# A change to a kernel

A Trainium2 kernel in Tile for eight cores. Each change is traced through the code before it is run; then its result is given, and at the end why.

## The inputs

From the reference program:

~~~python
D_MODEL = 1024
BATCH = 1
SEQ = 1024
DEPTH = 1
D_FF = 2816
CONV_K = 4
CHUNK = 64
EPS = 1e-6
GDN_HEADS = 8
GDN_HEAD_DIM = 128
GDN_W = GDN_HEADS * GDN_HEAD_DIM
SSM_HEADS = 16
SSM_HEAD_DIM = 64
SSM_GROUPS = 2
SSM_STATE = 128
SSM_W = SSM_HEADS * SSM_HEAD_DIM
SSM_BC_W = 2 * SSM_GROUPS * SSM_STATE
MIX_W = GDN_W + SSM_W
IN_W = 4 * GDN_W + 2 * GDN_HEADS + 2 * SSM_W + SSM_BC_W + SSM_HEADS
DT_MIN = 0.001
DT_MAX = 0.1
A_MIN = 1.0
A_MAX = 16.0
kernel_name = "hybrid_gdn_mamba2_macaron"
_drawn_inputs = setup_float32
def setup_float32(seed: int = 0) -> dict:
    key = jax.random.key(0)
    ks = jax.random.split(key, 23)
    f32 = jnp.float32
    def dense(k, shape, fan_in):
        return jax.random.normal(k, shape, f32) * (fan_in ** -0.5)
    def gain(k, shape):
        return 1.0 + 0.02 * jax.random.normal(k, shape, f32)
    def dt_bias(k, n):
        dt = jnp.exp(jax.random.uniform(k, (DEPTH, n), f32, math.log(DT_MIN), math.log(DT_MAX)))
        return dt + jnp.log(-jnp.expm1(-dt))
    def a_log(k, n):
        return jnp.log(jax.random.uniform(k, (DEPTH, n), f32, A_MIN, A_MAX))
    return {
        "x": jax.random.normal(ks[0], (BATCH, SEQ, D_MODEL), f32),
        "ffn1_norm": gain(ks[1], (DEPTH, D_MODEL)),
        "ffn1_w_gate": dense(ks[2], (DEPTH, D_MODEL, D_FF), D_MODEL),
        "ffn1_w_up": dense(ks[3], (DEPTH, D_MODEL, D_FF), D_MODEL),
        "ffn1_w_down": dense(ks[4], (DEPTH, D_FF, D_MODEL), D_FF),
        "mix_norm": gain(ks[5], (DEPTH, D_MODEL)),
        "w_in": dense(ks[6], (DEPTH, D_MODEL, IN_W), D_MODEL),
        "gdn_conv_w": dense(ks[7], (DEPTH, CONV_K, 3 * GDN_W), CONV_K),
        "gdn_a_log": a_log(ks[8], GDN_HEADS),
        "gdn_dt_bias": dt_bias(ks[9], GDN_HEADS),
        "gdn_norm_w": gain(ks[10], (DEPTH, GDN_HEAD_DIM)),
        "ssm_conv_w": dense(ks[11], (DEPTH, CONV_K, SSM_W + SSM_BC_W), CONV_K),
        "ssm_conv_b": 0.02 * jax.random.normal(ks[12], (DEPTH, SSM_W + SSM_BC_W), f32),
        "ssm_a_log": a_log(ks[13], SSM_HEADS),
        "ssm_dt_bias": dt_bias(ks[14], SSM_HEADS),
        "ssm_d": 1.0 + 0.1 * jax.random.normal(ks[15], (DEPTH, SSM_HEADS), f32),
        "ssm_norm_w": gain(ks[16], (DEPTH, SSM_W)),
        "w_out": dense(ks[17], (DEPTH, MIX_W, D_MODEL), MIX_W),
        "ffn2_norm": gain(ks[18], (DEPTH, D_MODEL)),
        "ffn2_w_gate": dense(ks[19], (DEPTH, D_MODEL, D_FF), D_MODEL),
        "ffn2_w_up": dense(ks[20], (DEPTH, D_MODEL, D_FF), D_MODEL),
        "ffn2_w_down": dense(ks[21], (DEPTH, D_FF, D_MODEL), D_FF),
        "final_norm": gain(ks[22], (D_MODEL,)),
    }
def setup_float32(seed=0):
    import zlib
    import numpy as np
    out = dict(_drawn_inputs(seed))
    spreads = {}
    factors = {'ffn1_norm': 5.068,
     'mix_norm': 2.769,
     'gdn_norm_w': 53.665,
     'ssm_conv_b': 19.326,
     'ssm_norm_w': 119.6,
     'ffn2_norm': 28.744,
     'final_norm': 22.579,
     'ssm_d': 39.44}
    for name, (base, spread) in spreads.items():
        noise = np.random.default_rng([zlib.crc32(name.encode()), seed]).standard_normal(out[name].shape)
        drawn = base * np.exp(spread * noise) if base else spread * noise
        out[name] = jnp.asarray(drawn.astype(out[name].dtype))
    for name, factor in factors.items():
        out[name] = (out[name] * factor).astype(out[name].dtype)
    return out
def setup_inputs():
    return {k: jnp.asarray(v).astype(jnp.bfloat16) for k, v in setup_float32(0).items()}
~~~

## The kernel

This version passes the check below. Parts that the changes do not touch are left out, as marked.

~~~python
import numpy as np
import ml_dtypes
from concourse import mybir
import concourse.bass as bass
BF = mybir.dt.bfloat16
F32 = mybir.dt.float32
I32 = mybir.dt.int32
AF = mybir.ActivationFunctionType
ALU = mybir.AluOpType
EPS = 1e-6
RG = [list(range(8))]
ALLC = ("core_a", "core_b", "hbm")
NEG = -1.0e9
def input_shard_spec():
    return {
        "ffn1_w_gate": (None, None, ALLC),
        "ffn1_w_up": (None, None, ALLC),
        "ffn2_w_gate": (None, None, ALLC),
        "ffn2_w_up": (None, None, ALLC),
    }
def _constants():
    i = np.arange(128)
    ident = np.eye(128, dtype=np.float32)
# ... lines 24 to 28 left out
    cols = [ident, ones, epsr, np.tile(maskneg, (1, 4))]
    for lev in range(7):
# ... lines 31 to 35 left out
    sel = np.zeros((128, 12), np.float32)
# ... lines 37 to 43 left out
def kernel(tc, ins, outs):
    nc = tc.nc
    V, S, T, G, Y = nc.vector, nc.scalar, nc.tensor, nc.gpsimd, nc.sync
# ... lines 47 to 51 left out
    with tc.sbuf_pool(name="w", bufs=1) as W, tc.sbuf_pool(name="t", bufs=1) as P, \
            tc.psum_pool(name="mm", bufs=4) as PM, tc.psum_pool(name="chain", bufs=2) as PC:
        ca = W.tile([128, 384], BF, name="ca")
        cb = W.tile([128, cb_np.shape[1] - 384], BF, name="cb")
        cf = W.tile([128, 256], F32, name="cf")
        ident, ones, epsr = ca[:, 0:128], ca[:, 128:256], ca[0:2, 256:384]
        mneg4 = cb[:, 0:512]
        lmask = [cb[:, 512 + 128 * l:640 + 128 * l] for l in range(7)]
        lm0T = cb[:, 1408:1536]
        sel0, nsel0 = 1536, 1548
        triu_f, ones_f = cf[:, 0:128], cf[:, 128:256]
        prow1 = W.tile([8, 128], BF, name="prow1")
        prow = W.tile([128, 128], BF, name="prow")
        srow = W.tile([1, 16], BF, name="srow")
        xh = [W.tile([128, 4, 1024], BF, name=f"x{i}", tag=f"x{i}") for i in range(2)]
        x = [xh[i // 4][:, i % 4, :] for i in range(8)]
        xo = W.tile([128, 1024], BF, name="xo", tag="xo")
        wgu1 = W.tile([128, 2, 8, 352], BF, name="wgu1", tag="wgu")
        win = W.tile([128, 8, 8, 128], BF, name="win", tag="win")
        wab = W.tile([128, 8, 4], BF, name="wab")
        wd1 = [W.tile([128, n, 1024], BF, name=f"wd1{n}", tag=f"wd{n}") for n in (18, 6)]
        V.memset(srow[:], 0.0)
        S.dma_start(out=ca[:], in_=cb_dram[:, 0:384])
        S.dma_start(out=prow1[:], in_=ins["ffn1_norm"][0].rearrange("(r c) -> r c", c=128))
# ... lines 76 to 84 left out
        def load_wd(wd, src):
            v = src[0].rearrange("(r f) d -> r f d", f=352)
            for r0, r1 in ((0, 3), (3, 6), (6, 8)):
                t, o = (wd[0], 3 * r0) if r0 < 6 else (wd[1], 0)
                for m, n in ((0, 128), (1, 128), (2, 96)):
                    Y.dma_start(out=t[0:n, o:o + 3 * (r1 - r0), :].rearrange("p (r m) d -> p r m d", m=3)[:, :, m, :],
                                in_=v[r0:r1, 128 * m:128 * m + n, :].rearrange("r p d -> p r d"))
# ... lines 92 to 94 left out
        Y.dma_start(out=cf[:], in_=cf_dram[:, :])
        Y.dma_start(out=cb[:], in_=cb_dram[:, 384:])
        wv = ins["w_in"][0].rearrange("(k p) c -> p k c", p=128)
        offs = [pid * 128 + 1024, pid * 128, pid * 128 + 2048, grp * 128 + 6160, grp * 128 + 6416,
# ... lines 99 to 103 left out
        pc = W.tile([128, 72], F32, name="pc")
        sb4 = W.tile([128, 8], F32, name="sb4")
        pw1 = PC.tile([128, 8], BF, name="pw1", tag="ch0")
        T.transpose(pw1[:], prow1[:], ident[0:8, 0:8])
        V.tensor_copy(pc[:, 28:36], pw1[:])
        def rsqrt(dst, src, scale, bias, shape):
            u = src
            if (scale, bias) != (1.0, 0.0):
                u_ = P.tile(shape, F32, name="nu", tag=f"nu{shape[-1]}")
                V.tensor_scalar(u_[:], src, scale, bias, op0=ALU.mult, op1=ALU.add)
                u = u_[:]
            y = P.tile(shape, F32, name="ny", tag=f"ny{shape[-1]}")
            q = P.tile(shape, F32, name="nq", tag=f"nq{shape[-1]}")
# ... lines 117 to 121 left out
        epst = W.tile([128, 1], F32, name="epst")
        V.memset(epst[:], EPS)
        def order(i, befores):
            for b_ in befores:
                tc.add_manual_dep(i.ins, b_.ins.name, dep, reason="group activation tables")
            return i
        EXPSET = "natural_log_exp_and_others"
        def expset(befores):
            return order(S.preload_act_table_set(EXPSET), befores)
        def rsqrt_act(dst, src, scale, shape, pre_, bias=None):
            u = P.tile(shape, F32, name="nu", tag=f"nu{shape[-1]}")
            order(S.activation(u[:], src, AF.Ln, bias=epst[0:shape[0], 0:1] if bias is None else bias, scale=scale), [pre_])
            return order(S.activation(dst, u[:], AF.Exp, scale=-0.5), [pre_])
        hT1 = [W.tile([128, 8, 512], BF, name=f"hT1{i}", tag=f"hA{i}") for i in range(2)]
        ssq = W.tile([128, 16], F32, name="ssq")
        junk = W.tile([128, 1024], BF, name="junk", tag="hr1")
        hacts = []
        pre0 = expset([])
        def head(c):
            tp = PM.tile([128, 8, 128], BF, name="tp", tag="mm")
            tr = [T.transpose(tp[:, k, :], x[c][:, k * 128:(k + 1) * 128], ident) for k in range(8)]
            dst = hT1[c // 4][:, :, (c % 4) * 128:(c % 4 + 1) * 128]
            V.tensor_tensor(dst[:, 0:6], tp[:, 0:6], pc[:, 28:34].unsqueeze(2).broadcast_to([128, 6, 128]), op=ALU.mult)
            for k in (6, 7):
                S.activation(dst[:, k], tp[:, k], AF.Copy, scale=pc[:, 28 + k:29 + k])
            return tr[0], tr[-1]
        def heads(*cs_):
            r = [head(c) for c in cs_]
            return r[0][0], r[-1][1]
        def row_scale(h):
# ... lines 152 to 154 left out
            if h == 0:
                hacts.append(rsqrt_act(rs, ssq[:, 4 * h:4 * h + 4], 1.0 / 1024, [128, 4], pre0))
            else:
                rsqrt(rs, ssq[:, 4 * h:4 * h + 4], 1.0 / 1024, EPS, [128, 4])
            hl = P.tile([128, 2, 4], BF, name="hl")
# ... lines 160 to 162 left out
            for i in range(2):
                d_ = P.tile([128, 4, 128], BF, name="dd", tag="b1", bufs=4)
                V.tensor_tensor(d_[:], ident.unsqueeze(1).broadcast_to([128, 4, 128]),
                                hl[:, i].unsqueeze(2).broadcast_to([128, 4, 128]), op=ALU.mult)
                dd.append(d_)
            R = PC.tile([128, 512], F32, name="R", tag=f"ch{h}")
            mm = [T.matmul(R[:], lhsT=ones, rhs=dd[i][:].rearrange("p a b -> p (a b)"), start=(i == 0), stop=(i == 1)) for i in range(2)]
            Rsb = P.tile([128, 512], F32, name="Rsb", tag="xn", bufs=3)
            S.copy(Rsb[:], R[:])
            return Rsb, mm
        heads(0, 1, 2, 3)
        silus, mms, acts, hidws = [], [], [], []
        def gate_up(h, wgu, rhs, hid, hooks={}, R=None, ps=None):
            after = []
            def group(acc, w, k0, n, u):
                nonlocal after
                for k in range(8):
                    mm = T.matmul(acc[0:n], lhsT=wgu[:, w, k, k0:k0 + n], rhs=rhs(k), start=(k == 0), stop=(k == 7))
                    order(mm, after)
                    after = []
                mms.append(mm)
                if u in hooks:
                    first, last = hooks[u]()
                    order(first, [mm])
                    after = [last]
            for m, n in ((0, 128), (1, 128), (2, 96)):
                pg = (PC if ps else PM).tile([128, 512], F32, name="pg", tag=ps or "mm")
                group(pg, 0, m * 128, n, 2 * m)
                sg = P.tile([128, 512], BF, name="sg", tag="b1", bufs=4)
                gin = pg
                if R is not None:
                    gin = P.tile([128, 512], F32, name="gin", tag="f2", bufs=3)
# ... lines 195 to 198 left out
                pu = (PC if ps else PM).tile([128, 512], F32, name="pu", tag=ps or "mm")
# ... lines 200 to 203 left out
        def r4(ap):
            return ap.rearrange("p (c l) -> p c l", l=128)
        def xchg(dst, src, kind):
            n = len(dst.shape)
            with tc.collective(replica_groups=RG, shared_outs=[dst], sems=1) as cc:
                (r,) = cc.sems
                if kind == "a2a":
                    inc = cc.remote_dma_broadcast_einops(dst, src, remote_sem=r, rearrange="R p S f -> S p R f")
                else:
                    inc = cc.remote_dma_broadcast_einops(dst, src, remote_sem=r, repeat="R p f -> S p R f")
                cc.wait_inc(r, inc, acquire=[dst])
        def gate_up_x(h, wgu, rhs, nm, hooks={}, R=None, ps=None):
            hid = W.tile([128, 8, 3, 64], BF, name=f"hid{h}", tag=f"hid{h}")
            G.memset(hid[96:128, :, 2, :], 0.0)
            hidws.append(gate_up(h, wgu, rhs, hid, hooks, R, ps))
            hr = W.tile([128, 8, 192], BF, name=f"hr{nm}{h}", tag=f"hr{h}")
            xchg(hr[:], hid[:].rearrange("p s m j -> p s (m j)"), "a2a")
            return hr
        def down(h, wd, hr, res, hooks={}, t0=0, nt=64, tail=0):
            w_ = 4 if tail else 8
            pd = [PM.tile([128, w_, nt], F32, name="pd", tag="mm") for _ in range(8 // w_)]
            kts = [(r, m, n) for r in range(8) for m, n in ((0, 128), (1, 128), (2, 96))]
            after = []
            def kt(i, cbks):
                r, m, n = kts[i]
                t, o = wd[r]
                for cbk in cbks:
                    mm = T.matmul(pd[cbk // w_][:, cbk % w_, :], lhsT=t[0:n, o + m, cbk * 128:(cbk + 1) * 128], rhs=hr[0:n, r, m * 64 + t0:m * 64 + t0 + nt],
                                  start=(i == 0 and cbk % w_ == 0), stop=(i == 23), skip_group_check=True)
                    order(mm, after)
                    after[:] = []
                return mm
            for i in range(24 - tail):
                mm = kt(i, range(8))
                if i in hooks:
                    first, last = hooks[i]()
                    order(first, [mm])
                    after = [last]
            for hf in ((range(0, 4), range(4, 8)) if tail else ()):
                for i in range(24 - tail, 24):
                    kt(i, hf)
            xn = P.tile([128, 8, nt], F32, name="xn", tag="xn", bufs=3)
            for sl, p_ in zip(halves(tail), pd):
                V.scalar_tensor_tensor(xn[:, sl], p_[:], 0.5, res[:, sl], op0=ALU.mult, op1=ALU.add)
            return xn
        def halves(tail):
            return (slice(0, 4), slice(4, 8)) if tail else (slice(0, 8),)
        def norm_a(xn, wcol):
            sq = P.tile([128, 8, 64], BF, name="sq", tag="b1", bufs=4)
            S.activation(sq[:], xn[:], AF.Square, scale=1.0 / 32)
            xw = P.tile([128, 8, 64], F32, name="xw", tag="f2", bufs=3)
            V.tensor_tensor(xw[:], xn[:], pc[:, wcol:wcol + 8].unsqueeze(2).broadcast_to([128, 8, 64]), op=ALU.mult)
            return sq, xw
        def norm_b(h, sq, xw, pre_=None):
            pn = PC.tile([128, 64], F32, name="pn", tag=f"ch{h}")
            mm = [T.matmul(pn[:], lhsT=ones[0:2, :], rhs=epsr[:, 0:64], start=True, stop=False)]
            mm += [T.matmul(pn[:], lhsT=ones, rhs=sq[:, k, :], start=False, stop=(k == 7)) for k in range(8)]
            rs = P.tile([128, 64], F32, name="rs")
            if pre_ is None:
                rsqrt(rs[:], pn[:], 1.0, 0.0, [128, 64])
            else:
                acts.append(rsqrt_act(rs[:], pn[:], 1.0, [128, 64], pre_, 0.0))
            hn = P.tile([128, 8, 64], BF, name="hn", tag="b1", bufs=4)
            w = V.tensor_tensor(hn[:], xw[:], rs[:].unsqueeze(1).broadcast_to([128, 8, 64]), op=ALU.mult)
            return hn, w, mm[0], mm[-1]
        def gather(hn, nm, tag):
            hg = W.tile([128, 8, 512], BF, name=nm, tag=tag)
            xchg(hg[:], hn[:].rearrange("p k j -> p (k j)"), "ag")
            return hg
        Rs = [[], []]
        def scale_hook(h):
            R, mm = row_scale(h)
            Rs[h].append(R)
            return mm[0], mm[-1]
        hr = [gate_up_x(0, wgu1, (lambda k: hT1[0][:, k, :]), "a",
                        {0: lambda: scale_hook(0), 1: lambda: heads(4, 5), 2: lambda: heads(6, 7)}, Rs[0])]
        pg_ = G.snap(G.partition_id())
        gg_ = G.snap(pg_ // 4)
# ... lines 282 to 298 left out
        G.dma_start(out=srow[:, 5:7], in_=ins["ssm_a_log"][:, bass.ds(pg_ * 2, 2)])
        hr.append(gate_up_x(1, wgu1, (lambda k: hT1[1][:, k, :]), "a", {0: lambda: scale_hook(1)}, Rs[1]))
        for d_ in wl[3:]:
            tc.add_manual_dep(d_.ins, hidws[1].ins.name, sdep, reason="weights after the exchange")
        xT = W.tile([128, 8, 128], F32, name="xT")
        tp = PM.tile([128, 8, 128], BF, name="tp", tag="mm")
        for k in range(8):
            order(T.transpose(tp[:, k, :], xo[:, k * 128:(k + 1) * 128], ident), mms[-1:])
        S.copy(xT[:], tp[:])
        tps = PC.tile([128, 72], BF, name="tps", tag="ch0")
        order(T.transpose(tps[:, 0:68], prow[0:68, :], ident[0:68, 0:68]), mms[-1:])
        V.tensor_copy(pc[:, 0:28], tps[:, 0:28])
        V.tensor_copy(pc[:, 36:68], tps[:, 36:68])
        bps = PC.tile([128, 12], F32, name="bps", tag="ch1")
        order(T.matmul(bps[:, 0:8], lhsT=ones[0:1, :], rhs=srow[:, 0:8], start=True, stop=True), mms[-1:])
        for t in range(2):
            order(T.matmul(bps[t * 64:(t + 1) * 64, 8:9], lhsT=srow[:, 8 + t:9 + t].broadcast_to([1, 64]), rhs=ones[0:1, 0:1],
                           start=True, stop=True), mms[-1:])
        V.tensor_copy(sb4[:], bps[:, 0:8])
        V.tensor_copy(pc[:, 68:69], bps[:, 8:9])
        dg = W.tile([128, 24, 128], BF, name="dg")
        for j in (4, 5, 6, 7, 8, 9, 10, 11, 0, 1, 2, 3, *range(12, 24)):
            V.tensor_scalar(dg[:, j, :], ident, pc[:, j:j + 1], None, op0=ALU.mult)
        x1, hg = [], []
        pre1 = expset(silus)
        negA = W.tile([128, 3], F32, name="negA")
        order(S.activation(negA[:], sb4[:, 4:7], AF.Exp), [pre1])
        V.tensor_scalar(negA[:], negA[:], -1.0, None, op0=ALU.mult)
        wds = [(wd1[0], 3 * r) if r < 6 else (wd1[1], 3 * r - 18) for r in range(8)]
        x1.append(down(0, wds, hr[0], xT[:, :, 0:64]))
        nh0 = norm_a(x1[0], 36)
        def hook0():
            hn, _, first, last = norm_b(0, *nh0, pre1)
            hg.append(gather(hn, "hg0", "x0"))
            return first, last
        x1.append(down(1, wds, hr[1], xT[:, :, 64:128], {5: hook0}))
        nh1 = norm_a(x1[1], 36)
        def ch(h, shape, dt, name):
            return PC.tile(shape, dt, name=name, tag=f"ch{h}")
# ... lines 338 to 340 left out
        def decays(h, pre_, fill=()):
            ex = exps[h]
            def E(*a, **k):
                i = S.activation(*a, **k)
                ex.append(order(i, [pre_]))
                return i
            pab = ch(h, [128, 4, 4], F32, "pab")
            for r in range(8):
                for k in range(8):
# ... lines 350 to 353 left out
            tt = P.tile([128, 4, 4], F32, name=f"tt{h}")
            V.tensor_tensor(tt[:], pab[:], sb4[:, 0:4].unsqueeze(1).broadcast_to([128, 4, 4]), op=ALU.add)
            na = P.tile([128, 4, 4], F32, name=f"na{h}")
            V.scalar_tensor_tensor(na[:], tt[:], -1.0, tt[:], op0=ALU.mult, op1=ALU.min)
            E(na[:], na[:], AF.Exp)
            E(na[:], na[:], AF.Ln, bias=1.0)
            sp = W.tile([128, 4, 4], F32, name=f"sp{h}")
            V.scalar_tensor_tensor(sp[:], tt[:], 0.0, na[:], op0=ALU.max, op1=ALU.add)
            gg = P.tile([128, 4, 3], F32, name=f"gg{h}")
            V.tensor_tensor(gg[:], sp[:, :, 0:3], negA[:].unsqueeze(1).broadcast_to([128, 4, 3]), op=ALU.mult)
            pcs = ch(h, [128, 2, 4, 3], F32, "pcs")
            order(T.matmul(pcs[:, 0], lhsT=triu_f, rhs=gg[:], start=True, stop=True), [f[1] for f in fill[:1]])
            T.matmul(pcs[:, 1], lhsT=ones_f, rhs=gg[:], start=True, stop=True)
            gc = W.tile([128, 4, 3], F32, name=f"gc{h}")
            V.tensor_copy(gc[:], pcs[:, 0])
            spl = P.tile([128, 4, 3, 3], BF, name=f"spl{h}")
            rem = P.tile([128, 4, 3], F32, name=f"rem{h}")
            V.tensor_copy(spl[:, :, :, 0], gc[:])
            V.tensor_tensor(rem[:], gc[:], spl[:, :, :, 0], op=ALU.subtract)
            V.tensor_copy(spl[:, :, :, 1], rem[:])
            V.tensor_tensor(rem[:], rem[:], spl[:, :, :, 1], op=ALU.subtract)
            V.tensor_copy(spl[:, :, :, 2], rem[:])
            ptr = ch(h, [128, 128], BF, "ptr")
            order(T.transpose(ptr[0:36, :], spl[:].rearrange("p a b c -> p (a b c)"), ident), [f[1] for f in fill[1:]])
            gr = P.tile([128, 128], BF, name=f"gr{h}")
            V.tensor_copy(gr[0:36], ptr[0:36])
            bt = P.tile([128, 4, 1], F32, name=f"bt{h}")
            V.tensor_tensor(bt[:], tt[:, :, 3:4], sp[:, :, 3:4], op=ALU.subtract)
            beta = W.tile([128, 4, 1], F32, name=f"beta{h}")
            E(beta[:], bt[:], AF.Exp)
            de = W.tile([128, 4, 3], F32, name=f"de{h}")
            V.tensor_tensor(de[:], pcs[:, 1], gc[:], op=ALU.subtract)
            E(de[:], de[:], AF.Exp)
            et = W.tile([128, 4, 3], F32, name=f"et{h}")
            E(et[:], pcs[:, 1], AF.Exp)
            eg = W.tile([128, 4, 1], F32, name=f"eg{h}")
            E(eg[:], gc[:, :, 0:1], AF.Exp)
            xe = W.tile([128, 4, 2], F32, name=f"xe{h}")
            V.tensor_tensor(xe[:], sp[:, :, 1:3], de[:, :, 1:3], op=ALU.mult)
            d = dict(sp=sp, beta=beta, de=de, et=et, eg=eg, xe=xe, er=[], D=[])
            def mat(q):
                pr = ch(h, [128, 4, 128], F32, "pr") if q == 0 else PM.tile([128, 4, 128], F32, name="pr", tag="mm")
                T.matmul(pr[:].rearrange("p a b -> p (a b)"), lhsT=ident, rhs=mneg4, start=True, stop=False,
                         skip_group_check=True)
                for c in range(4):
                    s_ = sel0 + c * 3 + q
                    T.matmul(pr[:, c, :], lhsT=cb[0:36, s_:s_ + 1].broadcast_to([36, 128]), rhs=gr[0:36, :],
                             start=False, stop=False, skip_group_check=True)
                T.matmul(pr[:].rearrange("p a b -> p (a b)"), lhsT=gr[0:36, :], rhs=cb[0:36, nsel0 + 512 * q:nsel0 + 512 * q + 512],
                         start=False, stop=True, skip_group_check=True)
                D = W.tile([128, 4, 128], BF, name=f"D{h}{q}")
                E(D[:], pr[:], AF.Exp)
                d["D"].append(D)
            def row(q):
                pe = PM.tile([128, 4, 128], F32, name="pe", tag="mm")
                for c in range(4):
                    s_ = sel0 + c * 3 + q
                    T.matmul(pe[:, c, :], lhsT=cb[0:36, s_:s_ + 1].broadcast_to([36, 128]), rhs=gr[0:36, :],
                             start=True, stop=True)
                e = W.tile([128, 4, 128], BF, name=f"er{h}{q}")
                E(e[:], pe[:], AF.Exp)
                d["er"].append(e)
            mat(0)
            d["rest"] = lambda: (mat(1), mat(2), row(0), row(1), row(2))
            return d
        halo = W.tile([128, 6, 4], BF, name="halo")
        V.memset(halo[:], 0.0)
        crow = [4, 0, 8, 16, 20, 12]
        onv = [(), ()]
        brow = [None, None, None, 25, 26, 24]
        scr = [None, None]
        dec = [None, None]
        def ip_a(h, m, befores=(), mid=None, eng=None, after=()):
            pi = PM.tile([128, 512], F32, name="pi", tag="mm")
            mm = [T.matmul(pi[:], lhsT=win[:, m, k, :], rhs=hg[h][:, :, k * 64:(k + 1) * 64], start=(k == 0), stop=(k == 7)) for k in range(8)]
            if mid is not None:
                order(mid(), [mm[-1]])
            if m >= 6:
                return mm[0], mm[-1], order(S.activation(scr[h][:, m, :], pi[:], AF.Silu), befores)
            pre = P.tile([128, 515], BF, name="pre", bufs=5)
            V.tensor_copy(pre[:, 0:3], halo[:, m, 0:3])
            if eng is None:
                order(S.copy(pre[:, 3:515], pi[:]), after)
            else:
                V.tensor_copy(pre[:, 3:515], pi[:])
            if h == 0:
                V.tensor_copy(halo[:, m, 0:3], pre[:, 512:515])
            return mm[0], mm[-1], pre
        def ip_b(h, m, pre, befores):
            if m in onv[h]:
                w = [pc[:, crow[m] + j:crow[m] + j + 1] for j in range(4)]
# ... lines 445 to 451 left out
                V.tensor_tensor(t[0], t[0], t[2], op=ALU.add)
                return order(S.activation(scr[h][:, m, :], t[0], AF.Silu, bias=pc[:, brow[m]:brow[m] + 1]), befores)
            pcv = PM.tile([128, 512], F32, name="pcv", tag="mm")
            for j in range(4):
                T.matmul(pcv[:], lhsT=dg[:, crow[m] + j, :], rhs=pre[:, j:j + 512], start=(j == 0), stop=(j == 3))
            bias = {} if brow[m] is None else dict(bias=pc[:, brow[m]:brow[m] + 1])
            return order(S.activation(scr[h][:, m, :], pcv[:], AF.Silu, **bias), befores)
        def inproj(h, m, befores):
            r = ip_a(h, m, befores)[2]
            return r if m >= 6 else ip_b(h, m, r, befores)
        def r4(ap):
            return ap.rearrange("p (c l) -> p c l", l=128)
        def cs(c):
            return slice(c * 128, (c + 1) * 128)
        chain = [dict(), dict()]
        def kprep(h):
            d, z = dec[h], chain[h]
            kT = scr[h][:, 0, :]
            ksq = P.tile([128, 512], BF, name="ksq", tag="b1", bufs=4)
            V.tensor_tensor(ksq[:], kT, kT, op=ALU.mult)
            pk1 = PM.tile([128, 4], F32, name="pk1", tag="mm")
            for c in range(4):
                mm = T.matmul(pk1[:, c:c + 1], lhsT=ksq[:, cs(c)], rhs=ones[:, 0:1], start=True, stop=True)
            ss = W.tile([128, 4, 1], F32, name=f"ss{h}")
            V.tensor_scalar(ss[:, :, 0], pk1[:], EPS, None, op0=ALU.add)
            bp = P.tile([128, 4, 1], F32, name=f"bp{h}")
            V.reciprocal(bp[:], ss[:])
            bq = P.tile([128, 4, 1], BF, name=f"bq{h}")
            V.tensor_tensor(bq[:], bp[:], d["beta"][:], op=ALU.mult)
            V.tensor_tensor(bp[:], bp[:], d["beta"][:], op=ALU.mult)
            bd = P.tile([128, 4, 128], BF, name="bd", tag="b1", bufs=4)
            V.tensor_tensor(bd[:], ident.unsqueeze(1).broadcast_to([128, 4, 128]), bq[:].broadcast_to([128, 4, 128]), op=ALU.mult)
            mids = []
            yield mm, mids
            pb = PM.tile([128, 512], F32, name="pb", tag="mm")
            order(T.matmul(pb[:], lhsT=ones, rhs=bd[:].rearrange("p a b -> p (a b)"), start=True, stop=True), mids)
            kb = P.tile([128, 512], BF, name="kb", tag="b1", bufs=4)
            V.tensor_tensor(kb[:], kT, pb[:], op=ALU.mult)
            pk = PM.tile([128, 4, 128], F32, name="pk", tag="mm")
            for c in range(4):
                T.matmul(pk[:, c, :], lhsT=kT[:, cs(c)], rhs=kb[:, cs(c)], start=True, stop=True)
            AT = P.tile([128, 4, 128], BF, name=f"AT{h}")
            V.tensor_tensor(AT[:], pk[:], d["D"][0][:], op=ALU.mult)
            fw = W.tile([128, 4, 1], F32, name=f"fw{h}")
            V.scalar_tensor_tensor(fw[:], bp[:], -1.0, d["eg"][:], op0=ALU.mult, op1=ALU.mult)
            fu = W.tile([128, 4, 1], F32, name=f"fu{h}")
            rsqrt(fu[:, :, 0], ss[:, :, 0], 1.0, 0.0, [128, 4])
            V.tensor_tensor(fu[:], fu[:], d["beta"][:], op=ALU.mult)
            z.update(AT=AT, fw=fw, fu=fu)
        def inverse(h):
            z = chain[h]
            AT = z["AT"]
            id4 = ident.unsqueeze(1).broadcast_to([128, 4, 128])
            Ts = TTs = None
            for lev in range(7):
                px = ch(h, [128, 4, 128], F32, "px")
                for c in range(4):
                    T.matmul(px[:, c, :], lhsT=AT[:, c, :], rhs=(ident if lev == 0 else Ts[:, c, :]), start=True, stop=True)
                X = P.tile([128, 4, 128], BF, name=f"X{h}", bufs=2)
                V.tensor_tensor(X[:], px[:], lmask[lev].unsqueeze(1).broadcast_to([128, 4, 128]), op=ALU.mult)
                TTn = P.tile([128, 4, 128], BF, name=f"TTs{h}", bufs=2)
                Tn = P.tile([128, 4, 128], BF, name=f"Ts{h}", bufs=2) if lev < 6 else None
                if lev == 0:
                    V.tensor_tensor(Tn[:], X[:], id4, op=ALU.add)
                    V.tensor_tensor(TTn[:], AT[:], lm0T.unsqueeze(1).broadcast_to([128, 4, 128]), op=ALU.mult)
                    V.tensor_tensor(TTn[:], TTn[:], id4, op=ALU.add)
                else:
                    if lev < 6:
                        pT = ch(h, [128, 4, 128], F32, "pT")
                        for c in range(4):
                            T.matmul(pT[:, c, :], lhsT=TTs[:, c, :], rhs=X[:, c, :], start=True, stop=True)
                        V.tensor_tensor(Tn[:], pT[:], Ts[:], op=ALU.add)
                    if lev < 6:
                        pTT = ch(h, [128, 4, 128], BF, "pTT")
                        for c in range(4):
                            T.transpose(pTT[:, c, :], Tn[:, c, :], ident)
                        S.copy(TTn[:], pTT[:])
                        Ts, TTs = Tn, TTn
                        yield lev
                        continue
                    pTT = ch(h, [128, 4, 128], F32, "pTT")
                    T.matmul(pTT[:].rearrange("p a b -> p (a b)"), lhsT=ident, rhs=TTs[:].rearrange("p a b -> p (a b)"),
                             start=True, stop=False, skip_group_check=True)
                    for c in range(4):
                        T.matmul(pTT[:, c, :], lhsT=X[:, c, :], rhs=TTs[:, c, :], start=False, stop=True, skip_group_check=True)
                    S.copy(TTn[:], pTT[:])
                Ts, TTs = Tn, TTn
                z["TT"] = TTs
                yield lev
        def tok(src, name):
            p_ = PM.tile([128, 4, 128], BF, name=name, tag="mm")
            for c in range(4):
                T.transpose(p_[:, c, :], src[:, cs(c)], ident)
            return p_
        def scanprep(h):
            d, z = dec[h], chain[h]
            kT, qT, vT = (scr[h][:, i, :] for i in range(3))
            pkt = tok(kT, "pkt")
            kw = P.tile([128, 4, 128], BF, name="kw") if h == 0 else wt[:, 0]
            V.tensor_tensor(kw[:], pkt[:], z["fw"][:].broadcast_to([128, 4, 128]), op=ALU.mult)
            kd = P.tile([128, 4, 128], BF, name="kd") if h == 0 else wt[:, 1]
            V.tensor_tensor(kd[:], pkt[:], d["de"][:, :, 0:1].broadcast_to([128, 4, 128]), op=ALU.mult)
            pvt = tok(vT, "pvt")
            vb = P.tile([128, 4, 128], BF, name="vb") if h == 0 else wt[:, 2]
            V.tensor_tensor(vb[:], pvt[:], z["fu"][:].broadcast_to([128, 4, 128]), op=ALU.mult)
            qsq = P.tile([128, 512], BF, name="qsq", tag="b1", bufs=4)
            S.activation(qsq[:], qT, AF.Square)
            pq1 = PM.tile([128, 4], F32, name="pq1", tag="mm")
            for c in range(4):
                T.matmul(pq1[:, c:c + 1], lhsT=qsq[:, cs(c)], rhs=ones[:, 0:1], start=True, stop=True)
            qe = P.tile([128, 4], F32, name=f"qe{h}")
            V.tensor_scalar(qe[:], pq1[:], EPS, EPS * 128.0, op0=ALU.add, op1=ALU.mult)
            qd = P.tile([128, 4, 128], BF, name="qd") if h == 0 else wt[:, 3]
            V.tensor_tensor(qd[:], r4(qT), d["er"][0][:], op=ALU.mult)
            pqk = PM.tile([128, 4, 128], F32, name="pqk", tag="mm")
            for c in range(4):
                T.matmul(pqk[:, c, :], lhsT=kT[:, cs(c)], rhs=qT[:, cs(c)], start=True, stop=True)
            PT = P.tile([128, 4, 128], BF, name="PT") if h == 0 else wt[:, 4]
            V.tensor_tensor(PT[:], pqk[:], d["D"][0][:], op=ALU.mult)
            z.update(kw=kw, kd=kd, vb=vb, qe=qe, qd=qd, PT=PT)
        Sg = W.tile([128, 128], F32, name="Sg")
        Ss = W.tile([128, 128], F32, name="Ss")
        Sall = [W.tile([128, 5, 128], BF, name=f"Sall{h}", tag=("xo", "Sall1")[h]) for h in range(2)]
        Ssall = [W.tile([128, 5, 128], BF, name=f"Ssall{h}") for h in range(2)]
        def scan(h, pe_after=None, act_after=None):
            d, z = dec[h], chain[h]
            TTs, kw, kd, vb = z["TT"], z["kw"], z["kd"], z["vb"]
            pW = ch(h, [128, 4, 128], F32, "pW")
            for c in range(4):
                T.matmul(pW[:, c, :], lhsT=TTs[:, c, :], rhs=kw[:, c, :], start=True, stop=True)
            Wk = P.tile([128, 4, 128], BF, name="Wk")
            V.tensor_copy(Wk[:], pW[:])
            pU = ch(h, [128, 4, 128], F32, "pU")
            for c in range(4):
                mm = T.matmul(pU[:, c, :], lhsT=TTs[:, c, :], rhs=vb[:, c, :], start=True, stop=True)
                order(mm, [pe_after] if pe_after is not None else [])
            U = P.tile([128, 4, 128], BF, name="U")
            order(S.copy(U[:], pU[:]), [act_after] if act_after is not None else [])
            pP = ch(h, [128, 4, 128], F32, "pP")
            for c in range(4):
                T.matmul(pP[:, c, :], lhsT=Wk[:, c, :], rhs=kd[:, c, :], start=True, stop=True)
            Pk = P.tile([128, 4, 128], BF, name="Pk")
            V.tensor_copy(Pk[:], pP[:])
            KS = ch(h, [128, 4, 128], F32, "KS")
            for c in range(4):
                T.matmul(KS[:, c, :], lhsT=kd[:, c, :], rhs=U[:, c, :], start=(c == 0), stop=True, skip_group_check=True)
            pWT = PM.tile([128, 4, 128], F32, name="pWT", tag="mm")
            for c in range(4):
                T.matmul(pWT[:, c, :], lhsT=kw[:, c, :], rhs=TTs[:, c, :], start=True, stop=True)
            WT = P.tile([128, 4, 128], BF, name="WT")
            S.copy(WT[:], pWT[:])
            for c in range(4):
                first = h == 0 and c == 0
                last = h == 1 and c == 3
                if last:
                    break
                nxt = Sall[h][:, c + 1, :] if c < 3 else Sall[1][:, 0, :]
                if first:
                    V.tensor_copy(nxt, KS[:, c, :])
                    V.tensor_copy(Sg[:], KS[:, c, :])
                    continue
                T.matmul(KS[:, c, :], lhsT=Pk[:, c, :], rhs=Sall[h][:, c, :], start=False, stop=True, skip_group_check=True)
                V.scalar_tensor_tensor(nxt, Sg[:], d["et"][:, c, 0:1], KS[:, c, :], op0=ALU.mult, op1=ALU.add)
                if not (h == 1 and c == 2):
                    V.scalar_tensor_tensor(Sg[:], Sg[:], d["et"][:, c, 0:1], KS[:, c, :], op0=ALU.mult, op1=ALU.add)
            pv = ch(h, [128, 4, 128], F32, "pv")
            for c in range(4):
                z0 = h == 0 and c == 0
                T.matmul(pv[:, c, :], lhsT=TTs[:, c, :], rhs=vb[:, c, :], start=True, stop=z0)
                if not z0:
                    T.matmul(pv[:, c, :], lhsT=WT[:, c, :], rhs=Sall[h][:, c, :], start=False, stop=True)
            vn = P.tile([128, 4, 128], BF, name="vn")
            V.tensor_copy(vn[:], pv[:])
            po = ch(h, [128, 4, 128], F32, "po")
            for c in range(4):
                z0 = h == 0 and c == 0
                if not z0:
                    T.matmul(po[:, c, :], lhsT=z["qd"][:, c, :], rhs=Sall[h][:, c, :], start=True, stop=False)
                T.matmul(po[:, c, :], lhsT=z["PT"][:, c, :], rhs=vn[:, c, :], start=z0, stop=True)
            oss = P.tile([128, 4, 1], F32, name="oss")
            osq = P.tile([128, 128], BF, name="osq")
# ... lines 633 to 636 left out
            on_ = P.tile([128, 4, 128], BF, name="on_", tag="b1", bufs=4)
            V.tensor_tensor(on_[:], po[:], oss[:].broadcast_to([128, 4, 128]), op=ALU.mult)
            pot = ch(h, [128, 512], BF, "pot")
            for c in range(4):
                T.transpose(pot[:, cs(c)], on_[:, c, :], ident)
            z["pot"] = pot
        def gate_gdn(h):
            V.scalar_tensor_tensor(mixs[h][:, :, 0, :], chain[h]["pot"][:].rearrange("p (s j) -> p s j", j=64), pc[:, 27:28],
                                   scr[h][:, 6, :].rearrange("p (s j) -> p s j", j=64), op0=ALU.mult, op1=ALU.mult)
        def ssd_a(h):
            d = dec[h]
            BT, CT, xTt = (scr[h][:, i, :] for i in range(3, 6))
            pg_ = PM.tile([128, 4, 128], F32, name="pg_", tag="mm")
# ... lines 650 to 654 left out
                V.tensor_tensor(m_[:], pg_[:], d["D"][1 + q][:], op=ALU.mult)
# ... lines 656 to 661 left out
            xdt = wt[:, 9].rearrange("p c (q e) -> p c q e", q=2)
            V.tensor_tensor(xdt[:], pxt4, d["sp"][:, :, 1:3].unsqueeze(3).broadcast_to([128, 4, 2, 64]), op=ALU.mult)
            xeb = wt[:, 10].rearrange("p c (q e) -> p c q e", q=2)
            V.tensor_tensor(xeb[:], pxt4, d["xe"][:].unsqueeze(3).broadcast_to([128, 4, 2, 64]), op=ALU.mult)
            pbt = tok(BT, "pbt")
            Bt = wt[:, 11]
            S.copy(Bt[:], pbt[:])
            pl = PM.tile([128, 4, 2, 64], F32, name="pl", tag="mm")
            for c in range(4):
                T.matmul(pl[:, c], lhsT=Bt[:, c, :], rhs=xeb[:, c], start=True, stop=True)
            for c in range(4):
                if h == 1 and c == 3:
                    break
                if h == 0 and c == 0:
                    V.tensor_copy(Ss[:], pl[:, c].rearrange("p q e -> p (q e)"))
                else:
                    for q in range(2):
                        V.scalar_tensor_tensor(Ss[:, q * 64:(q + 1) * 64], Ss[:, q * 64:(q + 1) * 64], d["et"][:, c, 1 + q:2 + q],
                                               pl[:, c, q, :], op0=ALU.mult, op1=ALU.add)
                S.copy(Ssall[h][:, c + 1, :] if c < 3 else Ssall[1][:, 0, :], Ss[:])
            py = PM.tile([128, 4, 128], F32, name="py", tag="mm")
            for c in range(4):
                z0 = h == 0 and c == 0
                for q in range(2):
                    T.matmul(py[q * 64:(q + 1) * 64, c, :], lhsT=xdt[:, c, q, :], rhs=M[q][:, c, :],
                             start=True, stop=z0, skip_group_check=True)
                    if not z0:
                        T.matmul(py[q * 64:(q + 1) * 64, c, :], lhsT=Ssall[h][:, c, q * 64:(q + 1) * 64], rhs=Ch[q][:, c, :],
                                 start=False, stop=True, skip_group_check=True)
            chain[h]["py"] = py
        def ssd_b(h):
            xTt, py = scr[h][:, 5, :], chain[h]["py"]
            yt = P.tile([128, 512], F32, name="yt", tag="f2", bufs=3)
            V.scalar_tensor_tensor(yt[:], xTt, pc[:, 68:69], py[:].rearrange("p a b -> p (a b)"), op0=ALU.mult, op1=ALU.add)
            V.tensor_tensor(mixs[h][:, :, 1, :], yt[:].rearrange("p (s j) -> p s j", j=64),
                            scr[h][:, 7, :].rearrange("p (s j) -> p s j", j=64), op=ALU.mult)
        def mix_x(h):
            mr = W.tile([128, 8, 128], BF, name=f"mr{h}", tag=f"hr{h}")
            xchg(mr[:], mixs[h][:].rearrange("p s t j -> p s (t j)"), "a2a")
            return mr
        for h in range(2):
            scr[h] = W.tile([128, 8, 512], BF, name=f"scr{h}", tag=f"hA{h}")
        mixs = [W.tile([128, 8, 2, 64], BF, name=f"mixs{h}", tag=f"hid{h}") for h in range(2)]
        wout = W.tile([128, 16, 1024], BF, name="wout", tag="wd18")
        wt = W.tile([128, 12, 4, 128], BF, name="wt", tag="wd6")
        wgu2 = W.tile([128, 2, 8, 352], BF, name="wgu2", tag="wgu")
        def mid0():
            hn, w, first, last = norm_b(1, *nh1, pre1)
            hg.append(gather(hn, "hg1", "x1"))
            wo = ins["w_out"][0].rearrange("(k p) d -> p k d", p=128)
            ld = [Y.dma_start(out=wout[:, 4 * i:4 * i + 4], in_=wo[:, 4 * i:4 * i + 4]) for i in range(4)]
            for i, nm in enumerate(("ffn2_w_gate", "ffn2_w_up")):
                ld.append(Y.dma_start(out=wgu2[:, i], in_=ins[nm][0].rearrange("(k p) f -> p k f", p=128)))
            for d_ in ld:
                tc.add_manual_dep(d_.ins, w.ins.name, sdep, reason="weights after the exchange")
            return first
# ... lines 718 to 731 left out
        next(g0)
        dec[0]["rest"]()
        next(g0)
        bc.append(ip_a(0, 4))
        dec[1]["rest"]()
        late = exps[0] + exps[1]
        next(g0)
# ... lines 739 to 762 left out
        def outproj_a(h):
            mr = mixr[h]
            sq = P.tile([128, 8, 64], BF, name="sq", tag="b1", bufs=4)
            sqs.append(S.activation(sq[:], mr[:, :, 64:128], AF.Square, scale=512 ** -0.5))
            pn = PC.tile([128, 2, 64], F32, name="pn2", tag=f"ch{h}")
            mm = [T.matmul(pn[:].rearrange("p g j -> p (g j)"), lhsT=ones[0:2, :], rhs=epsr, start=True, stop=False, skip_group_check=True)]
            mm += [T.matmul(pn[:, r // 4, :], lhsT=ones, rhs=sq[:, r, :], start=False, stop=(r % 4 == 3), skip_group_check=True) for r in range(8)]
            yw = P.tile([128, 8, 64], F32, name="xw", tag="f2", bufs=3)
            V.tensor_tensor(yw[:], mr[:, :, 64:128], pc[:, 60:68].unsqueeze(2).broadcast_to([128, 8, 64]), op=ALU.mult)
            rs = P.tile([128, 2, 64], F32, name="rs2")
            rsqrt(rs[:].rearrange("p g j -> p (g j)"), pn[:].rearrange("p g j -> p (g j)"), 1.0, 0.0, [128, 128])
            yn = P.tile([128, 2, 4, 64], BF, name="yn", tag="b1", bufs=4)
            V.tensor_tensor(yn[:], yw[:].rearrange("p (g r) j -> p g r j", g=2), rs[:].unsqueeze(2).broadcast_to([128, 2, 4, 64]), op=ALU.mult)
            yield mm[0], mm[-1]
            pd = PM.tile([128, 8, 64], F32, name="po_", tag="mm")
            for kt in range(16):
                rhs = mr[:, kt, 0:64] if kt < 8 else yn[:, (kt - 8) // 4, kt % 4, :]
                mm = [T.matmul(pd[:, cbk, :], lhsT=wout[:, kt, cbk * 128:(cbk + 1) * 128], rhs=rhs,
                               start=(kt == 0 and cbk == 0), stop=(kt == 15), skip_group_check=True) for cbk in range(8)]
                if kt % 8 == 0:
                    first = mm[0]
                if kt == 7:
                    yield first, mm[-1]
            xn = P.tile([128, 8, 64], F32, name="xn", tag="xn", bufs=3)
            V.tensor_tensor(xn[:], pd[:], x1[h][:], op=ALU.add)
            x2.append(xn)
            nas.append(norm_a(xn, 44))
            yield first, mm[-1]
        def outproj_b(h):
            hn, w, first, last = norm_b(h, *nas[h])
            hg2.append(gather(hn, f"hgb{h}", f"hA{h}"))
            return first, last, w
# ... lines 795 to 813 left out
        wd2 = [W.tile([128, n, 1024], BF, name=f"wd2{t}", tag=t) for n, t in ((4, "x0"), (4, "x1"), (8, "win"), (6, "wd6"), (18, "wd18"))]
        wds = [(wd2[0], 0), (wd2[1], 0), (wd2[2], 0), (wd2[2], 3), (wd2[3], 0), (wd2[3], 3), (wd2[4], 0), (wd2[4], 3)]
        v2 = ins["ffn2_w_down"][0].rearrange("(r f) d -> r f d", f=352)
        def load_wd2(r0, r1):
            t, o = wds[r0]
            return [Y.dma_start(out=t[0:n, o:o + 3 * (r1 - r0), :].rearrange("p (r m) d -> p r m d", m=3)[:, :, m, :],
                                in_=v2[r0:r1, 128 * m:128 * m + n, :].rearrange("r p d -> p r d")) for m, n in ((0, 128), (1, 128), (2, 96))]
# ... lines 821 to 823 left out
        def hook_b():
            first, last, w = outproj_b(1)
            for d_ in load_wd2(4, 6) + load_wd2(6, 8):
                tc.add_manual_dep(d_.ins, w.ins.name, sdep, reason="weights after the exchange")
            return first, last
        def hook_all():
            a_, b_, c_ = op1
            order(b_[0], [a_[1]])
            order(c_[0], [b_[1]])
            return a_[0], c_[1]
        hr2 = [gate_up_x(0, wgu2, (lambda k: hg2[0][:, :, k * 64:(k + 1) * 64]), "b", {1: hook_all, 2: hook_b}, ps="ch0")]
        hr2.append(gate_up_x(1, wgu2, (lambda k: hg2[1][:, :, k * 64:(k + 1) * 64]), "b"))
        pre3 = expset(silus)
        def fin_a(xn, nt=64, tail=0):
            sq = P.tile([128, 8, nt], BF, name="sq", tag="b1", bufs=4)
            xw = P.tile([128, 8, nt], BF, name="xwb", tag="b1", bufs=4)
            for sl in halves(tail):
                S.activation(sq[:, sl], xn[:, sl], AF.Square)
                V.tensor_tensor(xw[:, sl], xn[:, sl], pc[:, 52:60][:, sl].unsqueeze(2).broadcast_to([128, len(range(8)[sl]), nt]), op=ALU.mult)
            return sq, xw
        def fin_b(h, sq, xw, t0=0, nt=64):
            pn = PC.tile([2 * nt, 1], F32, name="pnf", tag=f"ch{h}")
            mm = [T.matmul(pn[q * nt:(q + 1) * nt], lhsT=sq[:, k, :], rhs=ones[:, 0:1], start=(k == 0), stop=(k == 7))
                  for q in range(2) for k in range(8)]
            pt = PM.tile([2 * nt, 4, 128], BF, name="pt", tag="mm")
            tr = [T.transpose(pt[(k // 4) * nt:(k // 4 + 1) * nt, k % 4, :], xw[:, k, :], ident) for k in range(8)]
            order(tr[0], [mm[-1]])
            rs = P.tile([2 * nt, 1], F32, name="rsf")
            rsqrt_act(rs[:], pn[:], 1.0 / 1024, [2 * nt, 1], pre3)
            ot = P.tile([2 * nt, 512], BF, name="ot", tag="b1", bufs=4)
            V.tensor_scalar(ot[:], pt[:].rearrange("p a b -> p (a b)"), rs[:], None, op0=ALU.mult)
            fg = W.tile([2 * nt, 2, 8, 256], BF, name=f"fg{h}{t0}", tag=f"hA{h}")
# ... lines 856 to 871 left out
~~~

## The check

Each version is built for the chip and then run in the instruction-level simulator with its race detector on. The run must end, and the outputs must be finite and agree with the reference within bounds. A version can fail by a data race, a semaphore race, a deadlock, NaN or inf, wrong values, a read of memory that it has not written, or a refusal by the build. The simulator fills memory that was never written with NaN and refuses most reads of bytes that still belong to an earlier tile. Tile gives a tile its slot at its first write; tiles of one tag take their slots in the order in which the code first writes them, while other ready work may be reordered; a deadlock over slots is found when the kernel is built. The race detector takes semaphore waits and drains, with what follows from them, as order. Queue order serves between TensorE's matmuls and transposes, except in the row-tile case below; on another engine it does not order a compute instruction's write after an earlier compute instruction's read, whatever the distance. It also counts as data races, when nothing orders them, two engines on one PSUM bank and 32-partition quadrant, reads included; two matmuls from different row tiles of one tiling mode into one bank and quadrant; and two Pool instructions in which different Q7 cores both read or both write the same 16 partitions, the cores being counted from each operand's start partition. A wait on an engine's compute instruction covers its earlier compute instructions. Most reads of SBUF or PSUM bytes last written under another tensor's name are refused, padding included.

## Change 1, to the kernel above

~~~diff
--- before.py
+++ after.py
@@ -391,30 +391,36 @@
             xe = W.tile([128, 4, 2], F32, name=f"xe{h}")
             V.tensor_tensor(xe[:], sp[:, :, 1:3], de[:, :, 1:3], op=ALU.mult)
             d = dict(sp=sp, beta=beta, de=de, et=et, eg=eg, xe=xe, er=[], D=[])
-            def mat(q):
-                pr = ch(h, [128, 4, 128], F32, "pr") if q == 0 else PM.tile([128, 4, 128], F32, name="pr", tag="mm")
-                T.matmul(pr[:].rearrange("p a b -> p (a b)"), lhsT=ident, rhs=mneg4, start=True, stop=False,
-                         skip_group_check=True)
+            ng = W.tile([128, 4, 3], F32, name=f"ng{h}")
+            V.tensor_scalar(ng[:], gc[:], -1.0, None, op0=ALU.mult)
+            def sel(p_, q, **k):
                 for c in range(4):
                     s_ = sel0 + c * 3 + q
-                    T.matmul(pr[:, c, :], lhsT=cb[0:36, s_:s_ + 1].broadcast_to([36, 128]), rhs=gr[0:36, :],
-                             start=False, stop=False, skip_group_check=True)
-                T.matmul(pr[:].rearrange("p a b -> p (a b)"), lhsT=gr[0:36, :], rhs=cb[0:36, nsel0 + 512 * q:nsel0 + 512 * q + 512],
-                         start=False, stop=True, skip_group_check=True)
+                    T.matmul(p_[:, c, :], lhsT=cb[0:36, s_:s_ + 1].broadcast_to([36, 128]), rhs=gr[0:36, :], stop=True, **k)
+            def neg(p_, **k):
+                T.matmul(p_[:].rearrange("p a b -> p (a b)"), lhsT=ident, rhs=mneg4, skip_group_check=True, **k)
+            def decay(p_, q):
                 D = W.tile([128, 4, 128], BF, name=f"D{h}{q}")
-                E(D[:], pr[:], AF.Exp)
+                for c in range(4):
+                    E(D[:, c, :], p_[:, c, :], AF.Exp, bias=ng[:, c, q:q + 1])
                 d["D"].append(D)
-            def row(q):
-                pe = PM.tile([128, 4, 128], F32, name="pe", tag="mm")
-                for c in range(4):
-                    s_ = sel0 + c * 3 + q
-                    T.matmul(pe[:, c, :], lhsT=cb[0:36, s_:s_ + 1].broadcast_to([36, 128]), rhs=gr[0:36, :],
-                             start=True, stop=True)
+            def row(p_, q):
                 e = W.tile([128, 4, 128], BF, name=f"er{h}{q}")
-                E(e[:], pe[:], AF.Exp)
+                E(e[:], p_[:], AF.Exp)
                 d["er"].append(e)
-            mat(0)
-            d["rest"] = lambda: (mat(1), mat(2), row(0), row(1), row(2))
+            pr = ch(h, [128, 4, 128], F32, "pr")
+            neg(pr, start=True, stop=False)
+            sel(pr, 0, start=False, skip_group_check=True)
+            decay(pr, 0)
+            def rest():
+                for q in range(3):
+                    pe = PM.tile([128, 4, 128], F32, name="pe", tag="mm")
+                    sel(pe, q, start=True)
+                    row(pe, q)
+                    if q:
+                        neg(pe, start=False, stop=True)
+                        decay(pe, q)
+            d["rest"] = rest
             return d
         halo = W.tile([128, 6, 4], BF, name="halo")
         V.memset(halo[:], 0.0)
~~~

### Trace

1. The diff has one hunk, inside `decays(h, ...)`.
 - A new tile `ng` [128,4,3] F32 in pool `W` is written by `V.tensor_scalar(ng[:], gc[:], -1.0, ...)`.
 - `mat(q)` is replaced by the helpers `sel`, `neg` and `decay`. The matmul against the `nsel0` columns of `cb` is gone; `bias=ng[:, c, q:q+1]` stands for it, in four activations per matrix.
 - `row` now takes a PSUM tile instead of allocating one.
 - The q=0 matrix still uses `pr`, tag `ch{h}`, with `neg` start=True and then `sel` start=False.
 - `rest()` allocates one `pe` per q (tag `mm`, 4 slots). It runs `sel` with start=True, then `row`, then for q=1,2 `neg` with start=False and `decay`. Formerly q=1,2 took two tiles each, `pr` and `pe`.

2. The new tile `ng`. Its source `gc` is written by `V.tensor_copy(gc[:], pcs[:, 0])` above, and `ng` is written whole before any `decay` reads it. The names `ng0` and `ng1` are distinct, so the two halves do not share a slot. It adds 48 bytes per partition for each half before padding. `ng[:, c, q:q+1]` is [128,1] F32 in SBUF, a legal per-partition bias for an ACTIVATE, which computes `func(scale * in + bias)`. Tile puts a semaphore between the VectorE write and the ScalarE read. Closed.

3. Does the bias carry the right value? The old product had `lhsT=gr[0:36, :]`, so its output at partition p was built from the split of `gc[p]`, row index c*9+q*3+s. The `nsel` columns are built in `_constants`, which is partly left out; by name they are the negated selector, giving -gc[p, c, q]. The new bias is exactly -gc[p, c, q] in F32, without the three-way bf16 split. The sum inside the exponential is therefore intended to be mask + gc[col] - gc[p], as before. The algebra closes.

4. The q=0 matrix. `neg(pr, start=True, stop=False)` writes all 512 F32 columns, which is the whole 2 KiB bank. All its written-bits are cleared and then set. `sel(pr, 0, start=False, ...)` then adds at c=0, 1, 2, 3, columns 0:128 up to 384:512, each with the bit set. After the four, every column holds mask + gc[col]. `decay(pr, 0)` reads four column blocks and writes `D[:, 0, :]` to `D[:, 3, :]`. `D` is fully written. `d["D"][0]` is right.

5. `rest()`, q=0. `sel(pe, 0, start=True)` runs four matmuls, each start=True, on disjoint 128-column blocks of one bank. Each overwrites its own columns and leaves the data of the others in place. `row(pe, 0)` reads all 512 columns once they are written. Nothing accumulates later, because `if q:` is false. `er[0]` is right.

6. `rest()`, q=1. Question: what are the written-bits when `neg(pe, start=False, stop=True)` arrives?
 - c=0, start=True: bits of the whole bank cleared, columns 0:128 written, their bits set.
 - c=1, start=True: the whole bank is cleared again, including 0:128; bits set only at 128:256.
 - c=2: bits set only at 256:384.
 - c=3: bits set only at 384:512.
 The Trainium skill's PSUM page states that `first_mm` clears the bits, not the data, over the full 2 KiB bank on the quadrants written, whichever bytes the matmul writes. All four blocks write 128 partitions of one bank, so no quadrant escapes. The data still reads correctly, so `row(pe, 1)` gives a correct `er[1]`.

7. Continuing q=1, `neg` covers 512 columns with start=False. By the same page, a matmul without `first_mm` adds where the bit is set and overwrites where it is clear. At columns 384:512 it adds, giving mask + gc[col]. At columns 0:384 it overwrites, leaving the mask alone: gc[col] is lost for chunks 0, 1 and 2. `skip_group_check=True` on `neg` removes the group check there and does not alter the bits. Could intervening work restore them? `row` is a ScalarE read of `pe`, and the page says VectorE and ScalarE leave the bits alone. No other TensorE write can enter this bank, since `pe` holds its slot until its last reader. The suspicion stands on every schedule. Other printed lines fit this rule: `KS` uses `start=(c == 0)` with later start=False adds, and `pv` completes each c before opening the next.

8. What `decay(pe, 1)` then computes. For c=0..2 it is exp(mask - gc[p]) in place of exp(mask + gc[col] - gc[p]). Where the mask holds `NEG` = -1e9 the result remains 0. In the unmasked region it is exp(-gc[p]). `gc` is a running sum of `sp * negA`, and `negA` is -exp(a_log), so `gc` is negative and falls along the chunk: the exponent is positive and grows with p. q=2 repeats the same fault.

9. How large is it? `mix_norm` is scaled by 2.769 over a normalised row, and `w_in` has variance 1/1024 over 1024 inputs, so the dt projections have a spread near 2.8. `ssm_dt_bias` lies between about -6.9 and -2.25. Softplus of such sums averages roughly 0.1 to 0.45 per token, and A lies between 1 and 16. Over 128 tokens |gc| therefore reaches the order of 100 for a middling head and several hundred for the faster ones. F32 and bf16 both overflow past exp(88.7). Sixteen heads over eight cores leave little room for all of them to stay under that.

10. Where does it go? In `ssd_a`, `V.tensor_tensor(m_[:], pg_[:], d["D"][1 + q][:], op=ALU.mult)` multiplies by the damaged matrices, and `M[q]` feeds `py` through `T.matmul(py[...], lhsT=xdt..., rhs=M[q][:, c, :])`. Inf of both signs summed in the array gives NaN; inf times zero gives NaN too. Lines of `ssd_a` between are left out, but both ends of that path are printed. `py` reaches `mixs[h]` and is exchanged to all cores. If some core does not overflow, its values are still wrong by factors of exp(|gc[col]|).

11. Races in the same bank. `neg(pe)` writes after the ScalarE read in `row`, and `decay` reads after `neg`. Tile tracks both on one tile and serialises different engines per bank, so read and write do not meet. The four `decay` activations are reads by one engine writing disjoint slices. Closed.

12. Slots and deadlock. `rest` first-writes three `pe` tiles per half instead of five, and each is finished by its own `decay` or `row` without needing a later tile. The `mm` pool of 4 is less loaded. More entries go into `exps[h]`, hence into `late`; each is an activation whose inputs come from earlier tiles of the same half, and `pre_` is the same preload. No new cycle appears in the printed lines; the users of `late` in lines 739 to 762 are left out.

13. Forecast. The build should go through and no race is seen. The fault of steps 6 and 7 is certain: six of the eight SSM decay blocks per half lose the column term. Two results compete, finite wrong values and overflow. With the sizes of step 9 the positive exponents exceed 88 in at least some heads, so inf in `D` and NaN after the matmul are expected before any comparison. Inf or NaN ranks first, plain wrong values second.

Verdict before the run: it produces NaN or inf (chance of passing: 3 in 100).

### Result

The version produced NaN or inf.

~~~text
concourse.bass_interp.WorkerFailure: Worker process crashed during simulation: 2 (exit code 1), 3 (exit code 1), 4 (exit code 1), 5 (exit code 1), 6 (exit code 1), 7 (exit code 1), 8 (exit code 1)
Worker 2 raised bass_rust.NonfiniteError: dt.float32@pe_1365_set:[[512, 128], [1, 128]]_acted has 1830 nonfinite elements, 11.16943359375%
(The other workers' errors are in this exception's `raised`, and on stderr.)
~~~

## Trying a fix

Steps 6 to 8 found it. Worker 2's `pe_1365`, [[512, 128], [1, 128]], is one 128-column chunk read by `decay`; 1830 of the 16384 results of its Exp activation (`_acted`, 11.17 %) are nonfinite. `sel` must open the bank only at `c == 0`, as `KS` does. No other printed accumulation has this slip.

~~~diff
--- before.py
+++ after.py
@@ -394,8 +394,9 @@
             ng = W.tile([128, 4, 3], F32, name=f"ng{h}")
             V.tensor_scalar(ng[:], gc[:], -1.0, None, op0=ALU.mult)
-            def sel(p_, q, **k):
+            def sel(p_, q, start, **k):
                 for c in range(4):
                     s_ = sel0 + c * 3 + q
-                    T.matmul(p_[:, c, :], lhsT=cb[0:36, s_:s_ + 1].broadcast_to([36, 128]), rhs=gr[0:36, :], stop=True, **k)
+                    T.matmul(p_[:, c, :], lhsT=cb[0:36, s_:s_ + 1].broadcast_to([36, 128]), rhs=gr[0:36, :],
+                             start=(start and c == 0), stop=True, **k)
             def neg(p_, **k):
                 T.matmul(p_[:].rearrange("p a b -> p (a b)"), lhsT=ident, rhs=mneg4, skip_group_check=True, **k)
@@ -416,5 +417,5 @@
                 for q in range(3):
                     pe = PM.tile([128, 4, 128], F32, name="pe", tag="mm")
-                    sel(pe, q, start=True)
+                    sel(pe, q, start=True, skip_group_check=True)
                     row(pe, q)
                     if q:
~~~

The first chunk clears the bank; the other three find clear bits, overwrite their columns and set them. All 512 bits are then set when `neg` adds, so unmasked exponents are gc[col] - gc[p], at most about zero. `pr` keeps start=False throughout. No tile or instruction is added. Left are the bias rounding and a second fault that the overflow hid, such as order around `late` in left-out lines; both look unlikely. Chance of passing: 91 in 100.

The patched version passed the check.

The pass confirms that opening the bank once restores the column term. No second fault around `late` showed; that doubt rested on left-out lines, as the forecast said. The patch, not run on a chip, is a cure: it makes the one start flag in `sel` depend on `c` and adds no wait. Of the two calls of `sel`, only the one on `pe` behaves differently. It gives up nothing of the change; one `pe` per q and the bias `ng` remain. `skip_group_check=True` only lifts the group check for the idiom that `KS` uses.

## Why change 1 failed

The deciding rule is on the PSUM page of the Trainium skill: a `first_mm` matmul clears the written-bits, not the data, of its whole 2 KiB bank on the quadrants it writes, and a matmul without it overwrites where a bit is clear. The old `row` could open each block with `start=True` because nothing accumulated there afterwards; the old `mat` opened once over 512 columns.

On a chip the skill page's measured rule gives the same lost term with no error raised, so a chip run is harmed too (not run).

The trace in hindsight. The forecast and its cause were right. Steps 6 and 7 decided it, and step 8 gave the overflowing exponent.

Step 9 is false in "averages roughly 0.1 to 0.45 per token": for a normal sum of spread 2.77 the mean softplus is about 0.03 at bias -6.9 and about 0.5 at -2.25. Its "middling head" figure of order 100 survives.

The result settles the doubt between finite and overflowing values. The message stops at the activation, so worker 2 did not reach the NaN of step 10. Step 3 rested on the left-out `_constants` and step 12 on left-out users of `late`; the pass of the patched version supports both.

To carry over. When a change adds a later start=False matmul to a PSUM tile that earlier matmuls filled block by block, replay the written-bits per bank and 32-partition quadrant: the last start=True write there clears all earlier bits, so only its columns and those that TensorE writes after it accumulate.
